# A change to a kernel

A Trainium2 kernel in Tile for eight cores. Each change is traced through the code before it is run; then its result is given, and at the end why.

## The inputs

From the reference program:

~~~python
D_MODEL = 1024
BATCH = 1
SEQ = 512
DEPTH = 2
HEAD_DIM = 64
Q_BLOCK = 128
SCALE = HEAD_DIM ** -0.5
A_HEADS = 4
B_HEADS = 6
C_HEADS = 6
D_PAIRS = ((128, 1), (512, 4), (2048, 16))
D_GROUPS = len(D_PAIRS)
D_HEADS_PER_GROUP = 2
D_HEADS = D_GROUPS * D_HEADS_PER_GROUP
N_BRANCH = 4
FFN_HIDDEN = 2816
REL_BUCKETS = 32
REL_MAX_DIST = 128
REL_HEADS = A_HEADS + D_HEADS
RMS_EPS = 1e-6
NEG_INF = -1e30
IN_SPLITS = (
    A_HEADS * 2 * HEAD_DIM, A_HEADS * 2 * HEAD_DIM, A_HEADS * 2 * HEAD_DIM,
    B_HEADS * HEAD_DIM, B_HEADS * HEAD_DIM, B_HEADS * HEAD_DIM,
    C_HEADS * HEAD_DIM, C_HEADS * HEAD_DIM, C_HEADS * HEAD_DIM, C_HEADS,
    D_HEADS * HEAD_DIM, D_HEADS * HEAD_DIM, D_HEADS * HEAD_DIM,
    N_BRANCH * D_MODEL,
)
D_IN = sum(IN_SPLITS)
BRANCH_WIDTHS = (A_HEADS * 2 * HEAD_DIM, B_HEADS * HEAD_DIM, C_HEADS * HEAD_DIM, D_HEADS_PER_GROUP * HEAD_DIM)
kernel_name = 'hybrid_gated_parallel_mixers'
_drawn_inputs = setup_float32
def setup_float32(seed: int = 0) -> dict:
    key = jax.random.key(0)
    ks = iter(jax.random.split(key, 32))
    L, D = DEPTH, D_MODEL
    def nrm(shape, scale):
        return jax.random.normal(next(ks), shape, jnp.float32) * scale
    def gain(shape):
        return 1.0 + nrm(shape, 0.02)
    return {
        'x': nrm((BATCH, SEQ, D), 1.0),
        'rel_table': nrm((REL_BUCKETS, REL_HEADS), 0.2),
        'ffn1_norm': gain((L, D)),
        'ffn1_w_in': nrm((L, D, 2 * FFN_HIDDEN), D ** -0.5),
        'ffn1_w_out': nrm((L, FFN_HIDDEN, D), FFN_HIDDEN ** -0.5),
        'mix_norm': gain((L, D)),
        'w_in': nrm((L, D, D_IN), D ** -0.5),
        'gate_bias': nrm((L, N_BRANCH * D), 0.02),
        'forget_bias': 2.0 + nrm((L, C_HEADS), 0.1),
        'a_q_norm': gain((L, HEAD_DIM)),
        'a_k_norm': gain((L, HEAD_DIM)),
        'a_lambda': nrm((L, 4, HEAD_DIM), 0.1),
        'a_subln': gain((L, 2 * HEAD_DIM)),
        'c_q_norm': gain((L, HEAD_DIM)),
        'c_k_norm': gain((L, HEAD_DIM)),
        'd_q_norm': gain((L, HEAD_DIM)),
        'd_k_norm': gain((L, HEAD_DIM)),
        'w_branch': jnp.concatenate([nrm((L, w, D), w ** -0.5) for w in BRANCH_WIDTHS], axis=1),
        'w_out': nrm((L, D, D), D ** -0.5),
        'ffn2_norm': gain((L, D)),
        'ffn2_w_in': nrm((L, D, 2 * FFN_HIDDEN), D ** -0.5),
        'ffn2_w_out': nrm((L, FFN_HIDDEN, D), FFN_HIDDEN ** -0.5),
    }
def setup_float32(seed=0):
    import zlib
    import numpy as np
    out = dict(_drawn_inputs(seed))
    spreads = {}
    factors = {'ffn1_norm': 4.053,
     'gate_bias': 8.0,
     'forget_bias': 32.288,
     'a_q_norm': 5.078,
     'a_k_norm': 4.835,
     'a_subln': 16.699,
     'c_q_norm': 8.0,
     'c_k_norm': 8.0,
     'd_q_norm': 8.0,
     'd_k_norm': 8.0,
     'ffn2_norm': 5.795}
    for name, (base, spread) in spreads.items():
        noise = np.random.default_rng([zlib.crc32(name.encode()), seed]).standard_normal(out[name].shape)
        drawn = base * np.exp(spread * noise) if base else spread * noise
        out[name] = __import__('jax').numpy.asarray(drawn.astype(out[name].dtype))
    for name, factor in factors.items():
        out[name] = (out[name] * factor).astype(out[name].dtype)
    return out
def setup_inputs():
    return {k: jnp.asarray(v).astype(jnp.bfloat16) for k, v in setup_float32(0).items()}
~~~

## The kernel

This version passes the check below. Parts that the changes do not touch are left out, as marked.

~~~python
import math
import numpy as np
import ml_dtypes
import concourse.bass as bass
from concourse import mybir
BF = mybir.dt.bfloat16
F16 = mybir.dt.float16
F32 = mybir.dt.float32
ACT = mybir.ActivationFunctionType
ALU = mybir.AluOpType
AX = mybir.AxisListType
GROUPS = [list(range(8))]
# ... lines 13 to 15 left out
CLAMP = -44.0
# ... lines 17 to 30 left out
def _consts():
# ... lines 32 to 36 left out
    ones = np.ones((128, 128), np.float32)
# ... lines 38 to 41 left out
    tri = -(i[:, None] >= i[None, :]).astype(np.float32)
    cb = np.concatenate([eye, anti, anti64, ones, blk, cmask, sneg], 1).astype(ml_dtypes.bfloat16)
    ch = np.concatenate([eye, smul, tri, -ones], 1).astype(np.float16)
    n1 = 511 - np.arange(768)
    n2 = 4 * (127 - np.arange(192))
    nn = np.concatenate([n1, n2])
    oh = (np.arange(32)[:, None] == _bucket(np.maximum(nn, 0))[None, :]).astype(ml_dtypes.bfloat16)
    mk = np.zeros((10, 960), np.float32)
# ... lines 50 to 54 left out
def kernel(tc, ins, outs):
    nc = tc.nc
    L = 2
# ... lines 58 to 62 left out
    oh_d = nc.inline_tensor(oh_np, name="koh")
    mk_d = nc.inline_tensor(mk_np, name="kmk")
    pid = nc.sync.partition_id()
    pa, pe_ = pid // 2, pid % 2
    ph, pr = pid // 4, pid % 4
    pb = (pid * 3) // 4
# ... lines 69 to 71 left out
    with ExitStack() as st:
        wp = st.enter_context(tc.sbuf_pool(name="wts", bufs=1))
        wf = st.enter_context(tc.sbuf_pool(name="wf", bufs=2))
        cp = st.enter_context(tc.sbuf_pool(name="cst", bufs=1))
        kv = st.enter_context(tc.sbuf_pool(name="kv", bufs=1))
        big = st.enter_context(tc.sbuf_pool(name="big", bufs=1))
        wk = st.enter_context(tc.sbuf_pool(name="wk", bufs=1))
        mm = st.enter_context(tc.psum_pool(name="mm", bufs=4))
        dp = st.enter_context(tc.tile_pool(name="dp", bufs=1, space=bass.MemoryType.DRAM))
        nc.scalar.preload_act_table_set("natural_log_exp_and_others")
        def PS(c):
            return mm.tile([128, 512], F32, name=f"ps{c}")
# ... lines 84 to 86 left out
        cb = cp.tile([128, cb_np.shape[1]], BF, name="cb")
        nc.sync.dma_start(out=cb[:], in_=cb_d[:, :])
        ident, anti, anti64 = cb[:, 0:128], cb[:, 128:256], cb[:, 256:320]
        ones, blk = cb[:, 320:448], cb[:, 448:576]
        cmask, sneg = cb[:, 576:704], cb[:, 704:832]
        ch = cp.tile([128, ch_np.shape[1]], F16, name="ch")
        nc.sync.dma_start(out=ch[:], in_=ch_d[:, :])
        identh, smul, tri, mones = ch[:, 0:128], ch[:, 128:256], ch[:, 256:384], ch[:, 384:512]
# ... lines 95 to 116 stand in the diff
        def load_mix(l):
            wi = ins["w_in"][l].rearrange("(k p) f -> p k f", p=128)
            t = wp.tile([128, 8, 1408], BF, name=f"wm{l}", tag="wm")
            def ld(dst, n, off):
                wload(out=t[:, :, dst:dst + n], in_=wi[:, :, bass.ds(off, n)])
            ld(0, 128, pa * 128)
            ld(128, 128, pa * 128 + 512)
            ld(256, 64, pb * 64 + 2688)
            ld(320, 64, pb * 64 + 1536)
            ld(384, 64, pb * 64 + 3072)
            ld(448, 64, pb * 64 + 1920)
            ld(512, 64, ph * 64 + 4230)
            ld(576, 1, pb + 3840)
            for g in range(3):
                ld(640 + 64 * g, 64, ph * 64 + 3846 + 128 * g)
                if g:
                    ld(768 + 64 * g, 64, ph * 64 + 4230 + 128 * g)
            ld(960, 128, pa * 128 + 1024)
            ld(1088, 64, pb * 64 + 2304)
            ld(1152, 64, pb * 64 + 3456)
            for g in range(3):
                ld(1216 + 64 * g, 64, ph * 64 + 4614 + 128 * g)
            gt = wp.tile([128, 8, 512], BF, name=f"wg{l}", tag="wg")
            for b in range(4):
                wload(out=gt[:, :, 128 * b:128 * b + 128],
                                  in_=wi[:, :, bass.ds(pid * 128 + 4998 + 1024 * b, 128)])
            wb = ins["w_branch"][l]
            wA = wp.tile([128, 4, 128], BF, name=f"wA{l}", tag="wA")
            wload(out=wA[:], in_=wb[0:512, bass.ds(pid * 128, 128)].rearrange("(a p) f -> p a f", p=128))
            wBC = wp.tile([128, 6, 128], BF, name=f"wBC{l}", tag="wBC")
            wload(out=wBC[0:64], in_=wb[512:896, bass.ds(pid * 128, 128)].rearrange("(a p) f -> p a f", p=64))
            wload(out=wBC[64:128], in_=wb[896:1280, bass.ds(pid * 128, 128)].rearrange("(a p) f -> p a f", p=64))
            wD = wp.tile([64, 2, 128], BF, name=f"wD{l}", tag="wD")
            wload(out=wD[:], in_=wb[1280:1408, bass.ds(pid * 128, 128)].rearrange("(a p) f -> p a f", p=64))
# ... lines 151 to 180 stand in the diff
        for c in range(2):
            nc.gpsimd.memset(pays[c][64:128, 384:448], 0.0)
        eps = cp.tile([128, 1], F32, name="eps")
# ... lines 184 to 189 stand in the diff
            nc.tensor.matmul(xps[:, 64 * k:64 * k + 64], lhsT=xin[:, 128 * k:128 * k + 128], rhs=ident[0:64, 0:64],
                             start=True, stop=True)
        for c in range(2):
            nc.vector.tensor_copy(xo[c][:], xps[:].rearrange("p (k c t) -> p k c t", k=8, c=2)[:, :, c, :])
        colps = PS(1)
        nc.tensor.matmul(colps[:, 0:48], lhsT=stf[:, :], rhs=ident[0:48, 0:48], start=True, stop=True)
        colf = cp.tile([128, 48], F32, name="colf")
        nc.vector.tensor_copy(colf[:], colps[:, 0:48])
        lam_init = [0.8 - 0.6 * math.exp(-0.3 * l) for l in range(L)]
        def setup_late():
            colp2 = PS(0)
            nc.tensor.matmul(colp2[:, 0:32], lhsT=stg[:, :], rhs=ident[0:32, 0:32], start=True, stop=True)
            col = cp.tile([128, 32], F32, name="col")
            nc.vector.tensor_copy(col[:], colp2[:, 0:32])
            for cq in (10, 14, 18):
                nc.vector.tensor_scalar(col[:, cq:cq + 2], col[:, cq:cq + 2], 0.125, None, op0=ALU.mult)
            for l in range(L):
                nc.vector.tensor_scalar(col[:, 8 + l:9 + l], col[:, 8 + l:9 + l], 1.0 - lam_init[l], None, op0=ALU.mult)
            fb = cp.tile([128, 2], F32, name="fb")
            nc.vector.tensor_copy(fb[64:65, :], fbt[64:65, :])
            lp = cp.tile([128, L, 2, 64], F32, name="lp")
            for l in range(L):
                lv = lamt[:, l, :, :].rearrange("p (a b) d -> p a b d", b=2)
                nc.vector.tensor_tensor(lp[:, l], lv[:, :, 0, :], lv[:, :, 1, :], op=ALU.mult)
            ls = cp.tile([128, 2 * L], F32, name="ls")
            nc.vector.tensor_reduce(ls[:], lp[:].rearrange("p l a d -> p (l a) d"), axis=AX.X, op=ALU.add)
            nc.scalar.activation(ls[:], ls[:], ACT.Exp)
            nlam = cp.tile([128, L], F32, name="nlam")
            for l in range(L):
                nc.vector.tensor_tensor(nlam[:, l:l + 1], ls[:, 2 * l + 1:2 * l + 2], ls[:, 2 * l:2 * l + 1], op=ALU.subtract)
                nc.vector.tensor_scalar(nlam[:, l:l + 1], nlam[:, l:l + 1], -lam_init[l], None, op0=ALU.add)
            bv = wk.tile([10, 960], BF, name="bv", tag="G0")
            for o, n in ((0, 512), (512, 448)):
                bps = PS(0)
                nc.tensor.matmul(bps[0:10, 0:n], lhsT=tbl[:, :], rhs=oh[:, o:o + n], start=True, stop=True)
                nc.vector.tensor_tensor(bv[:, o:o + n], bps[0:10, 0:n], mk[:, o:o + n], op=ALU.add)
            bd = dp.tile([10, 960], BF, name="bd")
            nc.sync.dma_start(out=bd[:], in_=bv[:])
            BA = cp.tile([128, 512], BF, name="BA")
            BD0 = cp.tile([64, 384], BF, name="BD0")
            BD12 = cp.tile([64, 2, 128], BF, name="BD12")
            def toep(dst, off, ap):
                src = bd[:]
                nc.sync.dma_start(out=dst, in_=bass.AP(src.tensor, src.offset + off, ap))
            toep(BA[:], pa * 960 + (1 - pe_), [[2, 128], [1, 512]])
            toep(BD0[:], (ph + 4) * 960 + (131 - pr), [[4, 64], [1, 384]])
            toep(BD12[:, 0, :], (ph + 6) * 960 + 768, [[1, 64], [1, 128]])
            toep(BD12[:, 1, :], (ph + 8) * 960 + 768, [[1, 64], [1, 128]])
            return nlam, BA, BD0, BD12, col, fb
        def allgather(out, in_, c):
            with tc.collective(replica_groups=GROUPS, shared_outs=[out], sems=1, stream=f"s{c}") as cc:
# ... lines 241 to 243 left out
        def alltoall(out, in_, c):
            with tc.collective(replica_groups=GROUPS, shared_outs=[out], sems=1, stream=f"s{c}") as cc:
# ... lines 246 to 248 left out
        def rstd(dst, ps, n, np_=128, base=0):
            nc.scalar.activation(dst, ps, ACT.Ln, bias=eps[base:base + np_, :], scale=1.0 / n)
            nc.scalar.activation(dst, dst, ACT.Exp, scale=-0.5)
        def TF(c):
            return wk.tile([128, 512], F32, name=f"tf{c}", bufs=4)
        def TH(c, dt=F16):
            return wk.tile([128, 512], dt, name=f"th{c}" if dt == F16 else f"tb{c}", tag=f"th{c}", bufs=6)
        def SM(c, shape, dt, name):
            return wk.tile(shape, dt, name=f"{name}{c}", bufs=1)
        def norm_gather(c, g0):
            with tc.high_priority(HP):
                sq = TH(c, BF)
                nc.scalar.activation(sq[:, 0:256], xo[c][:].rearrange("p k t -> p (k t)"), ACT.Square)
                ps = PS(c)
                for k in range(8):
                    nc.tensor.matmul(ps[:, 0:T8], lhsT=ones, rhs=sq[:, T8 * k:T8 * k + T8], start=(k == 0), stop=(k == 7))
                xg = SM(c, [128, 8, T8], F32, "xg")
                nc.vector.tensor_tensor(xg[:], xo[c][:], colf[:, g0:g0 + 8].unsqueeze(2).broadcast_to([128, 8, T8]), op=ALU.mult)
                r = SM(c, [128, T8], F32, "rx")
                rstd(r[:], ps[:, 0:T8], 1024.0)
                h = SM(c, [128, 8, T8], F16, "hx")
# ... lines 270 to 289 stand in the diff
                ps = PS(c)
                for d in range(2):
                    dt = 2 * dt2 + d
                    for j, (w_, r_) in enumerate(zip(wos, rhss)):
                        nc.tensor.matmul(ps[:, 256 * d:256 * d + 256], lhsT=w_[:, 128 * dt:128 * dt + 128], rhs=r_,
                                         start=(j == 0), stop=(j == len(wos) - 1))
                dst = part[:, :, 64 * dt2:64 * dt2 + 64].rearrange("p s (d t) -> p d s t", d=2)
# ... lines 297 to 302 left out
        def ffn(c, l, w, g0):
            wi, wo = W[w, l]
            hT = yield from norm_gather(c, g0)
            act = [SM(c, [128, 256], F16, f"act{j}") for j in range(3)]
            for j in range(3):
                n = 128 if j < 2 else 96
                ps = PS(c)
                for o in range(2):
                    for k in range(8):
                        nc.tensor.matmul(ps[0:n, 256 * o:256 * o + 256], lhsT=wi[:, k, 352 * o + 128 * j:352 * o + 128 * j + n],
                                         rhs=hk(hT, k), start=(k == 0), stop=(k == 7))
                t = TF(c)
                gc, e = t[0:n, 0:256], t[0:n, 256:512]
                nc.vector.tensor_scalar(gc, ps[0:n, 0:256], CLAMP, None, op0=ALU.max)
                nc.scalar.activation(e, gc, ACT.Exp, scale=-1.0)
                nc.scalar.activation(e, e, ACT.Ln, bias=1.0)
# ... lines 319 to 327 stand in the diff
            nlam, BA, BD0, BD12, col, fb = LATE[0]
            if c == 0:
                KV[l] = dict(
                    kA=kv.tile([128, 512], F16, name="kA"), kC=kv.tile([64, 512], F16, name="kC"),
                    kB=kv.tile([128, 512], F16, name="kB"), kD0=kv.tile([64, 512], F16, name="kD0"),
                    kD12=kv.tile([64, 2, 128], F16, name="kD12"), V=kv.tile([128, 4, 320], F16, name="V"),
                    V12=kv.tile([128, 128], F16, name="V12"), cumf=kv.tile([128, 512], F32, name="cumf"))
            d_ = KV[l]
            kA, kC, kB, kD0, kD12, V, V12, cumf = (d_[n] for n in ("kA", "kC", "kB", "kD0", "kD12", "V", "V12", "cumf"))
            t0 = 256 * c
            Lk = t0 + 256
            nkb = 2 * c + 2
            pay = pays[c]
            gaq, gak, gcq, gck, gdq, gdk = (col[:, 10 + 2 * i + l:11 + 2 * i + l] for i in range(6))
            hT = yield from norm_gather(c, 16 + 8 * l)
            hv = hT[:].rearrange("p r (k t) -> p k r t", k=8)
            hD = big.tile([128, 8, 64], F16, name=f"hD{c}")
            nc.vector.tensor_copy(hD[:].rearrange("p k (r t) -> p k r t", r=8), hv[:, :, :, bass.ds(vr, 8, 4)])
            hA = big.tile([128, 8, 128], F16, name=f"hA{c}")
            nc.vector.tensor_copy(hA[:].rearrange("p k (r t) -> p k r t", r=8), hv[:, :, :, bass.ds(ve, 16, 2)])
            hN = big.tile([128, 8, 256], F16, name=f"hN{c}", tag=f"hp{c}")
            nc.vector.tensor_copy(hN[:].rearrange("p k (r t) -> p k r t", r=8), hv)
            def proj(out, src, col0, n):
                for k in range(8):
                    nc.tensor.matmul(out, lhsT=wm[:, k, col0:col0 + n], rhs=hk(src, k) if src is hT else src[:, k, :],
                                     start=(k == 0), stop=(k == 7))
            def qknorm(pss, spans, items):
                sq, rs = TH(c, BF), TF(c)
                ss = PS(c)
                for (p0, p1, a, b) in spans:
                    nc.scalar.activation(sq[p0:p1, a:b], pss[p0:p1, a:b], ACT.Square)
                    nc.tensor.matmul(ss[p0:p1, a:b], lhsT=blk[p0:p1, p0:p1], rhs=sq[p0:p1, a:b], start=True, stop=True)
                    rstd(rs[p0:p1, a:b], ss[p0:p1, a:b], 64.0, p1 - p0, p0)
                for (dst, p0, p1, a, b, g) in items:
                    nc.vector.scalar_tensor_tensor(dst, pss[p0:p1, a:b], g[p0:p1, :], rs[p0:p1, a:b], op0=ALU.mult, op1=ALU.mult)
            psC = PS(c)
            proj(psC[:, 0:256], hT, 256, 128)
            proj(psC[:, 256:512], hT, 384, 128)
# ... lines 366 to 378 stand in the diff
            nc.vector.tensor_scalar(X, psD[64:65, 0:256], fb[64:65, l:l + 1], None, op0=ALU.add)
            nc.scalar.activation(Y, X, ACT.Abs)
            nc.scalar.activation(Y, Y, ACT.Exp, scale=-1.0)
            nc.scalar.activation(Y, Y, ACT.Ln, bias=1.0)
            nc.vector.scalar_tensor_tensor(Y, X, 0.0, Y, op0=ALU.min, op1=ALU.subtract)
            cur = cumf[64:65, t0:t0 + 256]
            nc.vector.tensor_tensor_scan(cur, onesrow[64:65, :], Y, 0.0 if c == 0 else cumf[64:65, t0 - 1:t0],
                                         op0=ALU.mult, op1=ALU.subtract)
            nr = ncum[:, t0:t0 + 256]
            nc.vector.tensor_copy(nr[64:65, :], cur)
            nc.vector.tensor_tensor(X, cur, nr[64:65, :], op=ALU.subtract)
            nc.vector.tensor_copy(nr[0:1, :], X)
# ... lines 391 to 396 stand in the diff
            for bi, lst in enumerate(zc):
                z = PS(c)
                for ii, (o, q0, n) in enumerate(lst):
                    kb = 2 * bi + ii
                    loc[kb] = (bi, o, q0, n)
                    nc.tensor.matmul(z[:, o:o + n], lhsT=kB[64:128, 128 * kb:128 * kb + 128], rhs=qB[64:128, q0:q0 + n],
                                     start=(ii == 0), stop=(kb < 2 * c), skip_group_check=True)
                    if kb >= 2 * c:
                        nc.tensor.matmul(z[:, o:o + 128], lhsT=ident, rhs=sneg, start=False, stop=True, skip_group_check=True)
                w_ = lst[-1][0] + lst[-1][2]
                ab = TF(c)
                u = TH(c)
                nc.scalar.activation(ab[:, 0:w_], z[:, 0:w_], ACT.Abs)
                nc.scalar.activation(ab[:, 0:w_], ab[:, 0:w_], ACT.Exp, scale=-1.0)
                nc.scalar.activation(ab[:, 0:w_], ab[:, 0:w_], ACT.Ln, bias=1.0)
# ... lines 412 to 422 stand in the diff
                    nc.tensor.matmul(ps[:, 0:320], lhsT=hN[:, k, 128 * jj:128 * jj + 128], rhs=wm[:, k, 960:1280],
                                     start=(k == 0), stop=(k == 7))
                if jj:
# ... lines 426 to 446 stand in the diff
                s = PS(c)
                nc.tensor.matmul(s[:, 0:Lb], lhsT=qC[:, 128 * b:128 * b + 128], rhs=kC[:, 0:Lb], start=True, stop=False, skip_group_check=True)
                nc.tensor.matmul(s[:, 0:Lb], lhsT=ones[0:65, :], rhs=ncum[0:65, 0:Lb], start=False, stop=False, skip_group_check=True)
                nc.tensor.matmul(s[:, Lb - 128:Lb], lhsT=ident, rhs=cmask, start=False, stop=True, skip_group_check=True)
                nm = SM(c, [128, 4], F32, f"nmC{b}")
                nc.vector.tensor_reduce(nm[:, 0:1], s[:, 0:Lb], axis=AX.X, op=ALU.max, negate=True)
                p = TH(c)
                nc.scalar.activation(p[:, 0:Lb], s[:, 0:Lb], ACT.Exp, bias=nm[:, 0:1], accum_out=nm[:, 1:2])
                nc.vector.reciprocal(nm[:, 2:3], nm[:, 1:2])
                dg = SM(c, [128, 128], F16, f"dgC{b}")
# ... lines 457 to 462 stand in the diff
                s = PS(c)
                nc.tensor.matmul(s[:, 0:Lk], lhsT=qA[64 * m:64 * m + 64, :], rhs=kA[64 * m:64 * m + 64, 0:Lk], start=True, stop=False,
                                 skip_group_check=True)
                nc.tensor.matmul(s[:, 0:Lk], lhsT=anti, rhs=BA[:, 512 - Lk:512], start=False, stop=True, skip_group_check=True)
                nc.vector.tensor_reduce(nmA[:, m:m + 1], s[:, 0:Lk], axis=AX.X, op=ALU.max, negate=True)
                p = TH(c)
                nc.scalar.activation(p[:, 0:Lk], s[:, 0:Lk], ACT.Exp, bias=nmA[:, m:m + 1], accum_out=nmA[:, 2 + m:3 + m])
                pm.append(p)
            nc.vector.reciprocal(nmA[:, 4:6], nmA[:, 2:4])
# ... lines 472 to 521 stand in the diff
            s0, s1 = PS(c), PS(c)
            nc.tensor.matmul(s0[0:64, 0:W0], lhsT=qD0[:], rhs=kD0[:, j0:Lk], start=True, stop=False, skip_group_check=True)
            nc.tensor.matmul(s0[0:64, 0:W0], lhsT=anti64[0:64, :], rhs=BD0[:, 384 - W0:384], start=False, stop=True, skip_group_check=True)
            for g in range(2):
                o = s1[0:64, W1 * g:W1 * g + W1]
                nc.tensor.matmul(o, lhsT=qD12[:, g, :], rhs=kD12[:, g, 0:W1], start=True, stop=False, skip_group_check=True)
# ... lines 528 to 530 left out
            nc.vector.tensor_reduce(nd[:, 1:2], s1[0:64, 0:2 * W1], axis=AX.X, op=ALU.max, negate=True)
            nc.vector.tensor_tensor(nd[:, 2:3], nd[:, 0:1], nd[:, 1:2], op=ALU.min)
            pd = SM(c, [64, 640], F16, "pd")
            nc.scalar.activation(pd[:, 0:W0], s0[0:64, 0:W0], ACT.Exp, bias=nd[:, 2:3], accum_out=nd[:, 3:4])
            nc.scalar.activation(pd[:, 384:384 + 2 * W1], s1[0:64, 0:2 * W1], ACT.Exp, bias=nd[:, 2:3], accum_out=nd[:, 4:5])
            nc.vector.tensor_tensor(nd[:, 5:6], nd[:, 3:4], nd[:, 4:5], op=ALU.add)
# ... lines 537 to 542 stand in the diff
                nc.tensor.matmul(tp[:, 64 * i:64 * i + 64], lhsT=pd[:, 128 * i:128 * i + 128], rhs=dgD[:], start=True, stop=True)
# ... lines 544 to 576 stand in the diff
            for i, pc in enumerate(HEADCORE):
                nc.tensor.matmul(pcd[:, 0:256], lhsT=wBC[0:64, i, :], rhs=oall[0:64, pc, 128:384], start=(i == 0), stop=(i == 5))
            for i, pc in enumerate(HEADCORE):
                nc.tensor.matmul(pab[:, 256:512], lhsT=wBC[64:128, i, :], rhs=oall[64:128, pc, 128:384], start=(i == 0), stop=(i == 5))
# ... lines 581 to 583 left out
            def gated(b, src, e):
# ... lines 585 to 589 left out
                    src = src.rearrange("p (e i) -> p i e", e=e)
                nc.vector.tensor_tensor(m, src, g, op=ALU.mult)
            gated(0, pab[:, 0:256], 2)
            gated(1, pcd[:, 0:256], 1)
# ... lines 594 to 605 stand in the diff
                yield from mix(c, l)
                yield from ffn(c, l, "ffn2", 32 + 8 * l)
            xb = SM(c, [128, 8, T8], BF, "xb")
            nc.vector.tensor_copy(xb[:], xo[c][:])
            ob = wk.tile([32, 1024], BF, name="obo", tag=f"G{c}")
            for hf in range(2):
                ps = PS(c)
                for k in range(4):
                    nc.tensor.matmul(ps[0:32, 128 * k:128 * k + 128], lhsT=xb[:, 4 * hf + k, :], rhs=ident, start=True, stop=True)
                if hf:
# ... lines 616 to 636 stand in the diff
~~~

## The check

Each version is built for the chip and then run in the instruction-level simulator with its race detector on. The run must end, and the outputs must be finite and agree with the reference within bounds. A version can fail by a data race, a semaphore race, a deadlock, NaN or inf, wrong values, a read of memory that it has not written, or a refusal by the build. The simulator fills memory that was never written with NaN and refuses most reads of bytes that still belong to an earlier tile. Tile gives a tile its slot at its first write; tiles of one tag take their slots in the order in which the code first writes them, while other ready work may be reordered; a deadlock over slots is found when the kernel is built. The race detector takes semaphore waits and drains, with what follows from them, as order. Queue order serves between TensorE's matmuls and transposes, except in the row-tile case below; on another engine it does not order a compute instruction's write after an earlier compute instruction's read, whatever the distance. It also counts as data races, when nothing orders them, two engines on one PSUM bank and 32-partition quadrant, reads included; two matmuls from different row tiles of one tiling mode into one bank and quadrant; and two Pool instructions in which different Q7 cores both read or both write the same 16 partitions, the cores being counted from each operand's start partition. A wait on an engine's compute instruction covers its earlier compute instructions. Most reads of SBUF or PSUM bytes last written under another tensor's name are refused, padding included.

## Change 1, to the kernel above

~~~diff
--- before.py
+++ after.py
@@ -95,22 +95,44 @@
         stf = cp.tile([48, 128], BF, name="stf")
         for i, n in enumerate(("ffn1_norm", "mix_norm", "ffn2_norm")):
             nc.sync.dma_start(out=stf[16 * i:16 * i + 16, :], in_=ins[n].rearrange("l (k p) -> (l k) p", p=128))
+        stg = cp.tile([32, 128], BF, name="stg")
+        nc.gpsimd.memset(stg[:], 0.0)
+        tbl = cp.tile([32, 10], BF, name="tbl")
+        oh = big.tile([32, 960], BF, name="oh", tag="oall1")
+        mk = big.tile([10, 960], F32, name="mk", tag="oall0")
+        lamt = cp.tile([128, L, 4, 64], BF, name="lamt")
+        fbt = cp.tile([128, 2], BF, name="fbt")
+        def small_loads():
+            nc.sync.dma_start(out=stg[0:8, :],
+                              in_=ins["gate_bias"].rearrange("l (b f) -> (l b) f", b=4)[:, bass.ds(pid * 128, 128)])
+            nc.sync.dma_start(out=stg[8:10, :], in_=ins["a_subln"][:, :])
+            for i, n in enumerate(("a_q_norm", "a_k_norm", "c_q_norm", "c_k_norm", "d_q_norm", "d_k_norm")):
+                nc.sync.dma_start(out=stg[10 + 2 * i:12 + 2 * i, :].rearrange("l (h d) -> l h d", h=2),
+                                  in_=ins[n][:, :].unsqueeze(1).broadcast_to([2, 2, 64]))
+            nc.sync.dma_start(out=tbl[:], in_=ins["rel_table"][:, :])
+            nc.sync.dma_start(out=oh[:], in_=oh_d[:, :])
+            nc.sync.dma_start(out=mk[:], in_=mk_d[:, :])
+            nc.sync.dma_start(out=lamt[:].rearrange("p l a d -> p (l a d)"),
+                              in_=ins["a_lambda"].rearrange("l a d -> (l a d)").partition_broadcast(128))
+            nc.sync.dma_start(out=fbt[64:65, 0:2], in_=ins["forget_bias"][:, bass.ds(pb, 1)].rearrange("l o -> o l"))
         W = {}
         paced = []
         def wload(out, in_):
             d = nc.sync.dma_start(out=out, in_=in_)
-            if len(paced) >= 3:
-                tc.add_manual_dep(d.ins, paced[-3].ins.name,
+            if len(paced) >= 2:
+                tc.add_manual_dep(d.ins, paced[-2].ins.name,
                                   mybir.DependencyInfo(mybir.DependencyClass.Sync, mybir.DependencyReason.DATA), reason="pace")
             paced.append(d)
-        def load_ffn(l, w):
+        def load_ffn(l, w, first=False):
             wi = ins[w + "_w_in"][l].rearrange("(k p) f -> p k f", p=128)
             t = wf.tile([128, 8, 704], BF, name="fi")
             for half in range(2):
                 wload(out=t[:, :, 352 * half:352 * half + 352],
-                                  in_=wi[:, :, bass.ds(pid * 352 + 2816 * half, 352)])
+                      in_=wi[:, :, bass.ds(pid * 352 + 2816 * half, 352)])
             o = wf.tile([128, 3, 1024], BF, name="fo")
             wo = ins[w + "_w_out"][l]
+            if first:
+                small_loads()
             wload(out=o[:, 0:2, :], in_=wo[0:256, :].rearrange("(j p) d -> p j d", p=128))
             wload(out=o[0:96, 2, :], in_=wo[256:352, :])
             W[w, l] = (t, o)
@@ -151,30 +173,6 @@
             wo = wp.tile([128, 1024], BF, name=f"wo{l}", tag="wo")
             wload(out=wo[:], in_=ins["w_out"][l])
             W["mix", l] = (t, gt, wA, wBC, wD, wo)
-        load_ffn(0, "ffn1")
-        stg = cp.tile([32, 128], BF, name="stg")
-        nc.gpsimd.memset(stg[:], 0.0)
-        for l in range(L):
-            nc.sync.dma_start(
-                out=stg[4 * l:4 + 4 * l, :],
-                in_=ins["gate_bias"][l].rearrange("(b f) -> b f", b=4)[:, bass.ds(pid * 128, 128)],
-            )
-        nc.sync.dma_start(out=stg[8:10, :], in_=ins["a_subln"][:, :])
-        for i, n in enumerate(("a_q_norm", "a_k_norm", "c_q_norm", "c_k_norm", "d_q_norm", "d_k_norm")):
-            for hf in range(2):
-                nc.sync.dma_start(out=stg[10 + 2 * i:12 + 2 * i, 64 * hf:64 * hf + 64], in_=ins[n][:, :])
-        fbt = cp.tile([128, 2], BF, name="fbt")
-        for l in range(L):
-            nc.sync.dma_start(out=fbt[64:65, l:l + 1], in_=ins["forget_bias"][l:l + 1, bass.ds(pb, 1)])
-        lamt = cp.tile([128, L, 4, 64], BF, name="lamt")
-        for l in range(L):
-            nc.sync.dma_start(out=lamt[:, l, :, :], in_=ins["a_lambda"][l].partition_broadcast(128))
-        oh = big.tile([32, 960], BF, name="oh", tag="oall1")
-        nc.sync.dma_start(out=oh[:], in_=oh_d[:, :])
-        mk = big.tile([10, 960], F32, name="mk", tag="oall0")
-        nc.sync.dma_start(out=mk[:], in_=mk_d[:, :])
-        tbl = cp.tile([32, 10], BF, name="tbl")
-        nc.sync.dma_start(out=tbl[:], in_=ins["rel_table"][:, :])
         ncum = cp.tile([128, 512], BF, name="ncum")
         nc.gpsimd.memset(ncum[:], 0.0)
         pays = [cp.tile([128, 448], F16, name=f"pay{c}") for c in range(2)]
@@ -184,6 +182,7 @@
         nc.vector.memset(eps[:], EPS)
         onesrow = cp.tile([128, 256], F32, name="onesrow")
         nc.vector.memset(onesrow[:], 1.0)
+        load_ffn(0, "ffn1", True)
         xo = [cp.tile([128, 8, T8], F32, name=f"xo{c}") for c in range(2)]
         xps = PS(0)
         for k in range(8):
@@ -270,20 +269,21 @@
                 nc.vector.tensor_tensor(h[:], xg[:], r[:].unsqueeze(1).broadcast_to([128, 8, T8]), op=ALU.mult)
                 hT = big.tile([128, 8, 256], F16, name=f"hT{c}")
                 allgather(hT[:], h[:].rearrange("p k t -> p (k t)"), c)
-            yield
+            yield 0.2, 4.2
             return hT
         def hk(hT, k):
             return hT[:, :, T8 * k:T8 * k + T8]
-        def residual(c, part, scale):
+        def residual(c, part, scale, odur):
             r8 = big.tile([128, 8, 256], F16, name=f"r8{c}")
             alltoall(r8[:], part[:], c)
-            yield
+            yield odur, 3.4
             with tc.high_priority(HP):
                 ps = PS(c)
                 for r in range(8):
                     nc.tensor.matmul(ps[:, 0:256], lhsT=identh, rhs=r8[:, r, :], start=(r == 0), stop=(r == 7))
                 nc.vector.scalar_tensor_tensor(xo[c][:], ps[:, 0:256].rearrange("p (k t) -> p k t", k=8), scale, xo[c][:],
                                                op0=ALU.mult, op1=ALU.add)
+            yield 1.05, 1.0
         def project_out(c, wos, rhss):
             part = big.tile([128, 8, 256], F16, name=f"part{c}", tag=f"hp{c}")
             for dt2 in range(4):
@@ -319,9 +319,10 @@
                 nc.scalar.activation(e, e, ACT.Exp, scale=-1.0)
                 nc.vector.tensor_tensor(gc, gc, ps[0:n, 256:512], op=ALU.mult)
                 nc.vector.tensor_tensor(act[j][0:n, :], gc, e, op=ALU.mult)
+                yield 2.1, 0.0 if j < 2 else 1.0
             ns = (128, 128, 96)
             part = project_out(c, [wo[0:ns[j], j, :] for j in range(3)], [act[j][0:ns[j], :] for j in range(3)])
-            yield from residual(c, part, 0.5)
+            yield from residual(c, part, 0.5, 3.1)
         KV = {}
         def mix(c, l):
             wm, wg, wA, wBC, wD, wo = W["mix", l]
@@ -366,13 +367,18 @@
             qB = SM(c, [128, 256], F16, "qB")
             nc.scalar.activation(qB[64:128, :], psC[64:128, 0:256], ACT.Copy, scale=0.125)
             nc.scalar.activation(kB[64:128, t0:t0 + 256], psC[64:128, 256:512], ACT.Copy)
+            yield 2.1, 0.0
             psD = PS(c)
             proj(psD[0:65, 0:256], hT, 512, 65)
+            qC = SM(c, [64, 256], F16, "qC")
+            psA = PS(c)
+            proj(psA[:, 128:384], hT, 128, 128)
+            yield 2.1, 0.0
+            qknorm(psC, [(0, 64, 0, 512)], [(qC[:], 0, 64, 0, 256, gcq), (kC[:, t0:t0 + 256], 0, 64, 256, 512, gck)])
             proj(psD[0:64, 256:320], hD, 640, 64)
             proj(psD[:, 320:384], hD, 704, 128)
             proj(psD[:, 384:448], hD, 832, 128)
-            qC = SM(c, [64, 256], F16, "qC")
-            qknorm(psC, [(0, 64, 0, 512)], [(qC[:], 0, 64, 0, 256, gcq), (kC[:, t0:t0 + 256], 0, 64, 256, 512, gck)])
+            proj(psA[:, 0:128], hA, 0, 128)
             fx = SM(c, [128, 256], F32, "fx")
             fe = SM(c, [128, 256], F32, "fe")
             X, Y = fx[64:65, :], fe[64:65, :]
@@ -391,6 +397,7 @@
             fy = SM(c, [128, 256], BF, "fy")
             nc.vector.tensor_copy(fy[64:65, :], X)
             nc.vector.tensor_tensor(nr[32:33, :], X, fy[64:65, :], op=ALU.subtract)
+            yield 1.8, 0.0
             zc = [[(0, 0, 256), (256, 128, 128)]] if c == 0 else [[(0, 0, 256), (256, 0, 256)], [(0, 0, 256), (256, 128, 128)]]
             loc = {}
             Z, U = [], []
@@ -412,11 +419,15 @@
                 nc.vector.scalar_tensor_tensor(u[:, 0:w_], z[:, 0:w_], 0.0, ab[:, 0:w_], op0=ALU.max, op1=ALU.add)
                 Z.append(z)
                 U.append(u)
-            psA = PS(c)
-            proj(psA[:, 128:384], hT, 128, 128)
-            proj(psA[:, 0:128], hA, 0, 128)
             qA = SM(c, [128, 128], F16, "qA")
             qknorm(psA, [(0, 128, 0, 384)], [(qA[:], 0, 128, 0, 128, gaq), (kA[:, t0:t0 + 256], 0, 128, 128, 384, gak)])
+            qD0 = SM(c, [64, 64], F16, "qD0")
+            qD12 = SM(c, [64, 2, 64], F16, "qD12")
+            qknorm(psD, [(0, 64, 0, 320), (0, 128, 320, 448)],
+                   [(kD0[:, t0:t0 + 256], 0, 64, 0, 256, gdk), (qD0[:], 0, 64, 256, 320, gdq),
+                    *[(qD12[:, g, :], 64 * g, 64 * g + 64, 320, 384, gdq) for g in range(2)],
+                    *[(kD12[:, g, 64 * c:64 * c + 64], 64 * g, 64 * g + 64, 384, 448, gdk) for g in range(2)]])
+            yield 0.8 + 0.5 * c, 0.0
             for jj in range(2):
                 ps = PS(c)
                 for k in range(8):
@@ -426,21 +437,26 @@
                     nc.scalar.copy(V[:, 2 * c + jj, :], ps[:, 0:320])
                 else:
                     nc.vector.tensor_copy(V[:, 2 * c + jj, :], ps[:, 0:320])
-            for kb in range(nkb):
-                bi, o, q0, n = loc[kb]
-                z = Z[bi]
-                nc.tensor.matmul(z[:, o:o + n], lhsT=tri, rhs=U[bi][:, o:o + n], start=False, stop=(kb == nkb - 1), skip_group_check=True)
-                for k2 in range(kb + 1, nkb):
-                    b2, o2, q2, n2 = loc[k2]
-                    oo = o + (q2 - q0)
-                    nc.tensor.matmul(z[:, oo:oo + n2], lhsT=mones, rhs=U[b2][:, o2:o2 + n2], start=False, stop=(k2 == nkb - 1),
-                                     skip_group_check=True)
-            AT = []
-            for bi, lst in enumerate(zc):
-                w_ = lst[-1][0] + lst[-1][2]
-                a = TH(c)
-                nc.scalar.activation(a[:, 0:w_], Z[bi][:, 0:w_], ACT.Exp)
-                AT.append(a)
+            ps = PS(c)
+            for k in range(8):
+                nc.tensor.matmul(ps[64 * c:64 * c + 64, 0:128], lhsT=hD[:, k, :], rhs=wm[:, k, 1280:1408], start=(k == 0), stop=(k == 7))
+            nc.scalar.copy(V12[64 * c:64 * c + 64, :], ps[64 * c:64 * c + 64, 0:128])
+            yield 3.1, 0.0
+            G = SM(c, [128, 1024], F32, "G")
+            def gate_pair(b2):
+                ps = PS(c)
+                gx_ = TF(c)
+                for d in range(2):
+                    b = 2 * b2 + d
+                    for k in range(8):
+                        nc.tensor.matmul(ps[:, 256 * d:256 * d + 256], lhsT=wg[:, k, 128 * b:128 * b + 128], rhs=hk(hT, k),
+                                         start=(k == 0), stop=(k == 7))
+                    cb_ = 4 * l + b
+                    nc.vector.tensor_scalar(gx_[:, 256 * d:256 * d + 256], ps[:, 256 * d:256 * d + 256], col[:, cb_:cb_ + 1], CLAMP,
+                                            op0=ALU.add, op1=ALU.max)
+                nc.scalar.activation(gx_[:], gx_[:], ACT.Exp, scale=-1.0)
+                nc.scalar.activation(gx_[:], gx_[:], ACT.Ln, bias=1.0)
+                nc.scalar.activation(G[:, 512 * b2:512 * b2 + 512], gx_[:], ACT.Exp, scale=-1.0)
             PC, DG = [], []
             for b in range(2):
                 Lb = t0 + 128 * b + 128
@@ -457,6 +473,7 @@
                 nc.vector.tensor_scalar(dg[:], identh, nm[:, 2:3], None, op0=ALU.mult)
                 PC.append(p)
                 DG.append(dg)
+            yield 0.6 + 0.6 * c, 0.0
             nmA = SM(c, [128, 8], F32, "nmA")
             pm = []
             for m in range(2):
@@ -472,50 +489,23 @@
             dgA = [SM(c, [128, 128], F16, f"dgA{m}") for m in range(2)]
             nc.vector.tensor_scalar(dgA[0][:], identh, nmA[:, 4:5], None, op0=ALU.mult)
             nc.vector.tensor_scalar(dgA[1][:], identh, nmA[:, 5:6], nlam[:, l:l + 1], op0=ALU.mult, op1=ALU.mult)
-            ob = PS(c)
+            yield 0.5 + 0.5 * c, 0.0
             for kb in range(nkb):
                 bi, o, q0, n = loc[kb]
-                nc.tensor.matmul(ob[0:64, q0:q0 + n], lhsT=V[:, kb, 128:192], rhs=AT[bi][:, o:o + n], start=(kb == 0),
-                                 stop=(kb == nkb - 1), skip_group_check=True)
-            nc.vector.tensor_copy(pay[0:64, 128:384], ob[0:64, 0:256])
-            for b in range(2):
-                Lb = t0 + 128 * b + 128
-                tp = PS(c)
-                for kb in range(Lb // 128):
-                    nc.tensor.matmul(tp[:, 128 * kb:128 * kb + 128], lhsT=PC[b][:, 128 * kb:128 * kb + 128], rhs=DG[b][:], start=True, stop=True)
-                pt = TH(c)
-                nc.vector.tensor_copy(pt[:, 0:Lb], tp[:, 0:Lb])
-                oc = PS(c)
-                for kb in range(Lb // 128):
-                    nc.tensor.matmul(oc[64:128, 0:128], lhsT=V[:, kb, 192:256], rhs=pt[:, 128 * kb:128 * kb + 128],
-                                     start=(kb == 0), stop=(kb == Lb // 128 - 1))
-                nc.scalar.copy(pay[64:128, 128 + 128 * b:256 + 128 * b], oc[64:128, 0:128])
-            tp = PS(c)
-            for kb in range(nkb):
-                for m in range(2):
-                    nc.tensor.matmul(tp[:, 128 * kb:128 * kb + 128], lhsT=pm[m][:, 128 * kb:128 * kb + 128], rhs=dgA[m][:],
-                                     start=(m == 0), stop=(m == 1))
-            pt = TH(c)
-            nc.scalar.copy(pt[:, 0:Lk], tp[:, 0:Lk])
-            oa = PS(c)
-            for kb in range(nkb):
-                nc.tensor.matmul(oa[:, 0:128], lhsT=V[:, kb, 0:128], rhs=pt[:, 128 * kb:128 * kb + 128], start=(kb == 0), stop=(kb == nkb - 1))
-            sqo = SM(c, [128, 128], BF, "sqo")
-            nc.scalar.activation(sqo[:], oa[:, 0:128], ACT.Square)
-            nc.tensor.matmul(oa[:, 128:256], lhsT=ones, rhs=sqo[:], start=True, stop=True)
-            ro = SM(c, [128, 128], F32, "ro")
-            rstd(ro[:], oa[:, 128:256], 128.0)
-            nc.vector.scalar_tensor_tensor(pay[:, 0:128], oa[:, 0:128], col[:, 8 + l:9 + l], ro[:], op0=ALU.mult, op1=ALU.mult)
-            qD0 = SM(c, [64, 64], F16, "qD0")
-            qD12 = SM(c, [64, 2, 64], F16, "qD12")
-            qknorm(psD, [(0, 64, 0, 320), (0, 128, 320, 448)],
-                   [(kD0[:, t0:t0 + 256], 0, 64, 0, 256, gdk), (qD0[:], 0, 64, 256, 320, gdq),
-                    *[(qD12[:, g, :], 64 * g, 64 * g + 64, 320, 384, gdq) for g in range(2)],
-                    *[(kD12[:, g, 64 * c:64 * c + 64], 64 * g, 64 * g + 64, 384, 448, gdk) for g in range(2)]])
-            ps = PS(c)
-            for k in range(8):
-                nc.tensor.matmul(ps[64 * c:64 * c + 64, 0:128], lhsT=hD[:, k, :], rhs=wm[:, k, 1280:1408], start=(k == 0), stop=(k == 7))
-            nc.scalar.copy(V12[64 * c:64 * c + 64, :], ps[64 * c:64 * c + 64, 0:128])
+                z = Z[bi]
+                nc.tensor.matmul(z[:, o:o + n], lhsT=tri, rhs=U[bi][:, o:o + n], start=False, stop=(kb == nkb - 1), skip_group_check=True)
+                for k2 in range(kb + 1, nkb):
+                    b2, o2, q2, n2 = loc[k2]
+                    oo = o + (q2 - q0)
+                    nc.tensor.matmul(z[:, oo:oo + n2], lhsT=mones, rhs=U[b2][:, o2:o2 + n2], start=False, stop=(k2 == nkb - 1),
+                                     skip_group_check=True)
+            AT = []
+            for bi, lst in enumerate(zc):
+                w_ = lst[-1][0] + lst[-1][2]
+                a = TH(c)
+                nc.scalar.activation(a[:, 0:w_], Z[bi][:, 0:w_], ACT.Exp)
+                AT.append(a)
+            yield 0.5 + c, 0.0
             W0 = 256 if c == 0 else 384
             j0 = Lk - W0
             W1 = 64 * (c + 1)
@@ -537,6 +527,31 @@
             nc.vector.reciprocal(nd[:, 6:7], nd[:, 5:6])
             dgD = SM(c, [64, 64], F16, "dgD")
             nc.vector.tensor_scalar(dgD[:], identh[0:64, 0:64], nd[:, 6:7], None, op0=ALU.mult)
+            yield 0.6, 0.0
+            gate_pair(0)
+            yield 2.1, 0.0
+            ob = PS(c)
+            for kb in range(nkb):
+                bi, o, q0, n = loc[kb]
+                nc.tensor.matmul(ob[0:64, q0:q0 + n], lhsT=V[:, kb, 128:192], rhs=AT[bi][:, o:o + n], start=(kb == 0),
+                                 stop=(kb == nkb - 1), skip_group_check=True)
+            nc.vector.tensor_copy(pay[0:64, 128:384], ob[0:64, 0:256])
+            PTC = []
+            for b in range(2):
+                Lb = t0 + 128 * b + 128
+                tp = PS(c)
+                for kb in range(Lb // 128):
+                    nc.tensor.matmul(tp[:, 128 * kb:128 * kb + 128], lhsT=PC[b][:, 128 * kb:128 * kb + 128], rhs=DG[b][:], start=True, stop=True)
+                pt = TH(c)
+                nc.vector.tensor_copy(pt[:, 0:Lb], tp[:, 0:Lb])
+                PTC.append(pt)
+            tp = PS(c)
+            for kb in range(nkb):
+                for m in range(2):
+                    nc.tensor.matmul(tp[:, 128 * kb:128 * kb + 128], lhsT=pm[m][:, 128 * kb:128 * kb + 128], rhs=dgA[m][:],
+                                     start=(m == 0), stop=(m == 1))
+            ptA = TH(c)
+            nc.scalar.copy(ptA[:, 0:Lk], tp[:, 0:Lk])
             tp = PS(c)
             nb = W0 // 128
             for i in range(nb):
@@ -544,33 +559,37 @@
             for g in range(2):
                 nc.tensor.matmul(tp[0:W1, 192 + 64 * g:256 + 64 * g], lhsT=pd[:, 384 + W1 * g:384 + W1 * g + W1], rhs=dgD[:],
                                  start=True, stop=True)
-            pt = TH(c)
-            nc.vector.tensor_copy(pt[:, 0:64 * nb], tp[:, 0:64 * nb])
-            nc.vector.tensor_copy(pt[0:W1, 192:320], tp[0:W1, 192:320])
+            ptD = TH(c)
+            nc.vector.tensor_copy(ptD[:, 0:64 * nb], tp[:, 0:64 * nb])
+            nc.vector.tensor_copy(ptD[0:W1, 192:320], tp[0:W1, 192:320])
+            yield 1.0 + c, 0.8
+            oa = PS(c)
+            for kb in range(nkb):
+                nc.tensor.matmul(oa[:, 0:128], lhsT=V[:, kb, 0:128], rhs=ptA[:, 128 * kb:128 * kb + 128], start=(kb == 0), stop=(kb == nkb - 1))
+            sqo = SM(c, [128, 128], BF, "sqo")
+            nc.scalar.activation(sqo[:], oa[:, 0:128], ACT.Square)
+            for b in range(2):
+                Lb = t0 + 128 * b + 128
+                oc = PS(c)
+                for kb in range(Lb // 128):
+                    nc.tensor.matmul(oc[64:128, 0:128], lhsT=V[:, kb, 192:256], rhs=PTC[b][:, 128 * kb:128 * kb + 128],
+                                     start=(kb == 0), stop=(kb == Lb // 128 - 1))
+                nc.scalar.copy(pay[64:128, 128 + 128 * b:256 + 128 * b], oc[64:128, 0:128])
             od = PS(c)
             for i in range(nb):
-                nc.tensor.matmul(od[0:64, 0:64], lhsT=V[:, j0 // 128 + i, 256:320], rhs=pt[:, 64 * i:64 * i + 64], start=(i == 0), stop=False)
+                nc.tensor.matmul(od[0:64, 0:64], lhsT=V[:, j0 // 128 + i, 256:320], rhs=ptD[:, 64 * i:64 * i + 64], start=(i == 0), stop=False)
             for g in range(2):
-                nc.tensor.matmul(od[0:64, 0:64], lhsT=V12[0:W1, 64 * g:64 * g + 64], rhs=pt[0:W1, 192 + 64 * g:256 + 64 * g], start=False, stop=(g == 1))
+                nc.tensor.matmul(od[0:64, 0:64], lhsT=V12[0:W1, 64 * g:64 * g + 64], rhs=ptD[0:W1, 192 + 64 * g:256 + 64 * g], start=False, stop=(g == 1))
             nc.vector.tensor_copy(pay[0:64, 384:448], od[0:64, 0:64])
+            nc.tensor.matmul(oa[:, 128:256], lhsT=ones, rhs=sqo[:], start=True, stop=True)
+            ro = SM(c, [128, 128], F32, "ro")
+            rstd(ro[:], oa[:, 128:256], 128.0)
+            nc.vector.scalar_tensor_tensor(pay[:, 0:128], oa[:, 0:128], col[:, 8 + l:9 + l], ro[:], op0=ALU.mult, op1=ALU.mult)
             oall = big.tile([128, 8, 448], F16, name=f"oall{c}")
             allgather(oall[:], pay[:], c)
-            G = SM(c, [128, 1024], F32, "G")
-            for b2 in range(2):
-                ps = PS(c)
-                gx_ = TF(c)
-                for d in range(2):
-                    b = 2 * b2 + d
-                    for k in range(8):
-                        nc.tensor.matmul(ps[:, 256 * d:256 * d + 256], lhsT=wg[:, k, 128 * b:128 * b + 128], rhs=hk(hT, k),
-                                         start=(k == 0), stop=(k == 7))
-                    cb_ = 4 * l + b
-                    nc.vector.tensor_scalar(gx_[:, 256 * d:256 * d + 256], ps[:, 256 * d:256 * d + 256], col[:, cb_:cb_ + 1], CLAMP,
-                                            op0=ALU.add, op1=ALU.max)
-                nc.scalar.activation(gx_[:], gx_[:], ACT.Exp, scale=-1.0)
-                nc.scalar.activation(gx_[:], gx_[:], ACT.Ln, bias=1.0)
-                nc.scalar.activation(G[:, 512 * b2:512 * b2 + 512], gx_[:], ACT.Exp, scale=-1.0)
-            yield
+            yield 1.0, 0.0
+            gate_pair(1)
+            yield 2.1, 3.6
             pab, pcd = PS(c), PS(c)
             for a in range(4):
                 nc.tensor.matmul(pab[:, 0:256], lhsT=wA[:, a, :], rhs=oall[:, 2 * a:2 * a + 2, 0:128], start=(a == 0), stop=(a == 3))
@@ -594,12 +613,11 @@
             gated(2, pab[:, 256:512], 1)
             gated(3, pcd[:, 256:512], 4)
             nc.vector.tensor_tensor(mt[:, 0:2], mt[:, 0:2], mt[:, 2:4], op=ALU.add)
+            yield 2.4, 2.6
             mg = SM(c, [128, 256], F16, "mg")
             nc.vector.tensor_tensor(mg[:], mt[:, 0], mt[:, 1], op=ALU.add)
             part = project_out(c, [wo], [mg[:]])
-            yield from residual(c, part, 1.0)
-        load_mix(0)
-        LATE = []
+            yield from residual(c, part, 1.0, 1.05)
         def stream(c):
             for l in range(L):
                 yield from ffn(c, l, "ffn1", 8 * l)
@@ -616,21 +634,33 @@
                     nc.scalar.copy(ob[:, 512:1024], ps[0:32, :])
                 else:
                     nc.vector.tensor_copy(ob[:, 0:512], ps[0:32, :])
-            oa = wp.tile([32, 8, 1024], BF, name=f"oout{c}", tag=("wm", "wg")[0])
+            oa = wp.tile([32, 8, 1024], BF, name=f"oout{c}", tag="wm")
             allgather(oa[:], ob[:], c)
             nc.sync.dma_start(out=outs[0][0, 256 * c:256 * c + 256, :].rearrange("(r t) d -> t r d", r=8), in_=oa[:])
-        live = [stream(0), stream(1)]
-        rounds = 0
-        while live:
-            rounds += 1
-            if rounds == 3:
-                LATE.append(setup_late())
-                load_ffn(0, "ffn2")
-                load_ffn(1, "ffn1")
-                load_mix(1)
-                load_ffn(1, "ffn2")
-            for g in list(live):
+        load_mix(0)
+        LATE = []
+        live = {0: stream(0), 1: stream(1)}
+        ready = {0: 0.0, 1: 0.0}
+        pe_t = 0.0
+        segs = 0
+        with tc.manual_schedule(engines={mybir.EngineType.PE}):
+            while live:
+                c = min(live, key=lambda i: (max(ready[i], pe_t), ready[i], i))
                 try:
-                    next(g)
+                    dur, lat = next(live[c])
                 except StopIteration:
-                    live.remove(g)
+                    del live[c]
+                    continue
+                pe_t = max(pe_t, ready[c]) + dur
+                ready[c] = pe_t + lat
+                segs += 1
+                if segs == 2:
+                    wps = PS(0)
+                    for _ in range(14):
+                        nc.tensor.matmul(wps[:, 0:256], lhsT=ident, rhs=cb[:, 0:256], start=True, stop=True)
+                if segs == 4:
+                    LATE.append(setup_late())
+                    load_ffn(0, "ffn2")
+                    load_ffn(1, "ffn1")
+                    load_mix(1)
+                    load_ffn(1, "ffn2")
~~~

### Trace

1. The hunks, in the diff's order.
- Small loads move into `small_loads()`, called inside `load_ffn(0, "ffn1", True)`. They write `stg`, `tbl`, `oh` (tag `oall1`), `mk` (tag `oall0`), `lamt` and `fbt`.
- `wload` paces against `paced[-2]` instead of `paced[-3]`.
- `load_ffn` moves below the `onesrow` memset.
- Yields now carry (duration, latency) pairs, and `residual` takes `odur` and yields a second time.
- In `mix`, psA's hT projection moves ahead of the qknorm of psC. The qknorms of psA and psD follow the z loop. The `tri`/`mones` matmuls and `AT` move after V, V12, the C scores and the A scores. Gates split into `gate_pair`. Outputs are regrouped with `PTC`, `ptA` and `ptD`.
- The driver picks a stream by modelled time, inside `tc.manual_schedule(engines={mybir.EngineType.PE})`. `setup_late` runs at segs == 4, after a 14-matmul warm-up at segs == 2.

2. Small loads: do shapes match?
- `gate_bias` viewed as `(l b) f` has l stride 4096 = 4 × 1024, so the merge is regular: 8 rows × 128 into `stg[0:8]`.
- `a_subln` fills rows 8 to 9. Six norms fill rows 10 to 21, each source broadcast to [2, 2, 64] against a destination viewed as `l h d`.
- Rows 22 to 31 come from `nc.gpsimd.memset(stg[:], 0.0)`, which precedes the DMAs; Tile orders that overlap.
- `lamt` takes 2·4·64 = 512 values per partition. `fbt[64:65, 0:2]` takes [1, 2].
All bytes read by `setup_late` are written under the same names.

3. Is `LATE[0]` filled before `mix` reads it? A stream's first `ffn` yields once in `norm_gather`, three times in the j loop and twice in `residual`, so `mix` cannot start before that stream's seventh resume. `setup_late` runs after segment 4, and `load_mix(0)` runs before the loop. `oh` and `mk` are read in `setup_late`, ahead of any `oall` write. This closes.

4. Pacing: each weight DMA waits on the one two earlier, which was created earlier on the same queue. No backward edge appears.

5. PSUM slots. `mm` has `bufs=4` and `PS(c)` makes a [128, 512] F32 tile named `ps{c}`. That is 2 KiB per partition, one bank; two names × 4 = 8 banks, all of PSUM. Each stream therefore has four slots, and no spare bank exists.

6. Stream 0 in `mix`.
- psC, psD, psA, then the psC qknorm's `ss`: four slots, all filled.
- That `ss` is released after `rstd`, and psC after the `scalar_tensor_tensor` items.
- `zc` has one list for c == 0, so one z: psD, psA, z0 live.
- `qknorm(psA)` needs `ss`: the fourth slot. It is released, then psA, and `qknorm(psD)` fits.
Stream 0 gets through.

7. Stream 1 in `mix`.
- psC, psD, psA, ss: four. After the psC qknorm, psD and psA remain. psD must stay because `qknorm(psD, ...)` is still ahead; psA because `qknorm(psA, ...)` is ahead.
- For c = 1 `zc` has two lists, so `z = PS(c)` runs twice: z0 and z1. Live: psD, psA, z0, z1, four of four.
- Next, `qknorm(psA, ...)` executes `ss = PS(c)`, first written by `nc.tensor.matmul(ss[p0:p1, a:b], lhsT=blk...)`. This is a fifth tile.

8. Can any of the four be released before that matmul?
- psA: its last readers are the items `scalar_tensor_tensor(dst, pss..., rs...)`, and `rs` comes from `rstd` of this very `ss`. No.
- psD: its last readers need the next `ss`, later still in the tag's first-write order. No.
- z0, z1: their accumulation is unfinished (`lhsT=tri`, `lhsT=mones`, into `z[:, o:o + n]`) and their last reader is `nc.scalar.activation(a[:, 0:w_], Z[bi][:, 0:w_], ACT.Exp)`. Those matmuls now stand after `qknorm(psA)`, `qknorm(psD)`, V, V12, the C scores and the A scores.

9. The old code also had five: psD, z0, z1, psA, then psA's `ss`. What let it through? The `tri` and `mones` matmuls need only z, U and constants, and no new `ps1` slot. `AT` needs a `th1` slot, not PSUM. With TensorE work free to be reordered, those matmuls could run ahead of the blocked `ss`, `AT` could read z, and z0 and z1 were released. The count itself was therefore not fatal; the freedom to reorder was the exit.

10. Does that exit remain? All stream code is now traced inside `tc.manual_schedule(engines={mybir.EngineType.PE})`. By its name and by the driver's modelled `pe_t`, this keeps TensorE in the traced order. Then `ss` of psA must issue before any `tri` matmul of stream 1; `ss` waits for a slot, the slot waits for `AT`, `AT` waits for `tri`, and `tri` stands behind `ss` on TensorE. The cycle is closed. Stream 0's segments cannot break it: they use `ps0` slots, and TensorE segments traced after the blocked matmul are held as well. No yield separates z1 from `qknorm(psA)` either, and one would not change the traced order.

11. Other slots, briefly. `th1` has six: U0, U1, two C p's and two A p's fill it; AT0 then takes U0's slot after the `tri` matmuls, which need no `th` slot. Later `pt` tiles follow `ob`, which frees AT, and the PC tiles go after their transposes. From V onward `ps1` holds z0, z1 and up to two more, which fits. `bv` and `G` share tag `G0`, with `bv` first and finished. The warm-up tile `wps` has no reader and is released after its matmuls.

12. Forecast. The first fault met is at build time, on every schedule that keeps the TensorE order: a slot deadlock in stream 1's `mix`, layer 0, at the `ss` of `qknorm(psA)`, with psD, psA, z0 and z1 holding all four `ps1` banks. The remaining doubt is whether the manual schedule still permits TensorE to be reordered, on which the printed lines say no more than the name.

Verdict before the run: it deadlocks (chance of passing: 12 in 100).

### Result

The version deadlocked.

~~~text
concourse.bass_interp.DeadlockException: Deadlock detected!
Tile wm1_389 (needed by I-390, InstDMACopy from kernel.py::121) is waiting for a slot of tag 'wm' of pool 'wts' (bufs=1); all of that tag's slots are held by wm0_186.
Tile ps1_968 (needed by I-970, InstMatmult from kernel.py::360) is waiting for a slot of tag 'ps1' (without tag= or offset=, a tile's tag is its name) of pool 'mm' (bufs=4); all of that tag's slots are held by ps1_801, ps1_811, ps1_945, ps1_954.
If the tiles on a line above must be live at the same time, raise bufs= for their tag or give some of them another tag.
Core 0, ins I-391, InstDMACopy from kernel.py::121 deadlocked waiting for instruction I-390, InstDMACopy from kernel.py::121 to start in instruction I-391
Core 0, ins I-392, InstDMACopy from kernel.py::121 deadlocked waiting for instruction I-390, InstDMACopy from kernel.py::121 to complete in instruction I-392
Core 0, ins I-396, InstDMACopy from kernel.py::121 deadlocked waiting for instruction I-394, InstDMACopy from concourse/kernel
~~~

## Trying a fix

Steps 7 to 10 found this: ps1_968, needed by matmul I-970, is the `ss` of `qknorm(psA)`; ps1_801, ps1_811, ps1_945 and ps1_954 are psD, psA, z0 and z1. wm1_389 merely waits behind it. The repair must free psA before the two z tiles.

~~~diff
--- before.py
+++ after.py
@@ -399,4 +399,6 @@
             nc.vector.tensor_tensor(nr[32:33, :], X, fy[64:65, :], op=ALU.subtract)
             yield 1.8, 0.0
+            qA = SM(c, [128, 128], F16, "qA")
+            qknorm(psA, [(0, 128, 0, 384)], [(qA[:], 0, 128, 0, 128, gaq), (kA[:, t0:t0 + 256], 0, 128, 128, 384, gak)])
             zc = [[(0, 0, 256), (256, 128, 128)]] if c == 0 else [[(0, 0, 256), (256, 0, 256)], [(0, 0, 256), (256, 128, 128)]]
             loc = {}
@@ -420,6 +422,4 @@
                 Z.append(z)
                 U.append(u)
-            qA = SM(c, [128, 128], F16, "qA")
-            qknorm(psA, [(0, 128, 0, 384)], [(qA[:], 0, 128, 0, 128, gaq), (kA[:, t0:t0 + 256], 0, 128, 128, 384, gak)])
             qD0 = SM(c, [64, 64], F16, "qD0")
             qD12 = SM(c, [64, 2, 64], F16, "qD12")
~~~

Before the z loop, psD, psA and `ss` take three banks, and psA and `ss` are then released. z0, z1, psD and the `ss` of `qknorm(psD)` make exactly four. V, V12 and the scores use two banks beside z0 and z1. The `th1` count stays at six, and AT follows the release of U. The remaining risk is a fault in left-out lines or in the fixed TensorE order that the deadlock hid. Chance of passing: 77 in 100.

The patched version passed the check.

The pass confirms that the slot cycle was the build's only deadlock and that the `wm` wait went with it; the patched version was not run on a chip. The patch removes the cycle itself. It gives up tracing the z matmuls ahead of psA's norm, in both streams. "The repair must free psA before the two z tiles" is too strong: running `qknorm(psD, ...)` alone ahead of the z loop also leaves four live tiles.

## Why change 1 failed

The rule is a count from the code: four `ps1` slots, and at most four tiles live at any point of the TensorE order, a helper's `ss` included. Before change 1 the same five tiles stood ahead of the `tri` matmuls in code order, but TensorE had no manual schedule, so ready `tri` matmuls could run first and let `AT` release the z tiles.

On a chip. The build stops while the instructions are being ordered, so no program exists and nothing reaches a chip.

The trace in hindsight. The forecast was right. Steps 7, 8 and 10 decided it, and they hold: four tiles held, none releasable before the fifth, TensorE order fixed. The result settles the doubt left in step 12: ordering under the manual schedule was strict enough to deadlock. That part was a guess from the name, since the printed lines do not define it. The trace did not name the `wm` wait; step 4 looked only at pacing edges. The patched version keeps the manual schedule and passes with one norm moved, so the count of live tiles decided, not the manual schedule alone.

To carry over. When a change fixes one engine's order by hand, or moves the matmuls that finish an accumulation later, count the live PSUM tiles of each tag in code order, including the scratch tile a helper allocates, for the stream with the most blocks.
